# A change to a kernel

A Trainium2 kernel in raw Bass. Each change is traced through the code before it is run; then its result is given, and at the end why.

## The inputs

From the reference program:

~~~python
D_MODEL = 1024
BATCH = 1
SEQ = 512
DEPTH = 1
CHUNK = 64
N_PREV_CHUNKS = 8
BAND_CHUNKS = N_PREV_CHUNKS + 1
N_HEADS = 16
HEAD_DIM = 64
D_ATTN = N_HEADS * HEAD_DIM
D_CONV = D_MODEL
CONV_WIDTH = 3
MAX_REL = 256
D_FF = 4 * D_MODEL
N_BRANCHES = 2
EPS = 1e-6
NEG_INF = -1e30
DEPTH_2 = 2
F32 = jnp.float32
N_MIXERS = 4
GRID_W = 64
MEM_LEN = 256
NORM_EPS = 1e-6
ATT_HEADS = 16
ATT_KV_HEADS = 4
ATT_HEAD_DIM = D_MODEL // ATT_HEADS
ATT_Q_W = ATT_HEADS * ATT_HEAD_DIM
ATT_KV_W = ATT_KV_HEADS * ATT_HEAD_DIM
ROPE_THETA = 10000.0
WINDOW = 128
ATT_BLOCK = 128
NA_ROWS_MAX = 8
NA_COLS = 16
NA_QCOLS = 16
NA_KCOLS = NA_QCOLS + NA_COLS
X_HEADS = 4
X_HEAD_DIM = 128
X_W = X_HEADS * X_HEAD_DIM
HG_KEY_DIM = 128
HG_HEADS = D_MODEL // HG_KEY_DIM
HG_VAL_DIM = D_MODEL // HG_HEADS
HG_W = HG_HEADS * HG_KEY_DIM
HG_CHUNK = 16
SSM_INNER = 2 * D_MODEL
SSM_HEAD_DIM = 64
SSM_HEADS = SSM_INNER // SSM_HEAD_DIM
SSM_GROUPS = 8
SSM_HEADS_PER_GROUP = SSM_HEADS // SSM_GROUPS
def setup_inputs(seed=0):
    out = dict(first_inputs(seed))
    for name, value in second_inputs(seed + 1).items():
        if name != "x":
            out[name + "_2"] = value
    return out
def setup_inputs(seed=0):
    import zlib
    import numpy as np
    out = dict(_drawn_inputs(seed))
    spreads = {}
    factors = {'q_norm_g': 8.0,
     'k_norm_g': 8.0,
     'conv_b': 4.901,
     'b_gate': 8.0,
     'mem_norm_g_2': 4.602,
     'a_sink_2': 8.0,
     'b_lb_logits_2': 60.632,
     'ffn_conv_b_2': 4.283,
     'b_norm_g_2': 8.0}
    for name, (base, spread) in spreads.items():
        noise = np.random.default_rng([zlib.crc32(name.encode()), seed]).standard_normal(out[name].shape)
        drawn = base * np.exp(spread * noise) if base else spread * noise
        out[name] = jnp.asarray(drawn.astype(out[name].dtype))
    for name, factor in factors.items():
        out[name] = (out[name] * factor).astype(out[name].dtype)
    return out
~~~

## The kernel

This version passes the check below. Parts that the changes do not touch are left out, as marked.

~~~python
import itertools
from contextlib import ExitStack
import numpy as np
import concourse.bass as bass
from concourse import mybir
F32 = mybir.dt.float32
F32R = mybir.dt.float32r
ALU = mybir.AluOpType
ACT = mybir.ActivationFunctionType
P = 128
T = 512
D = 1024
DT = D // P
BLOCKS = T // P
# ... lines 15 to 17 left out
RING = 6
SLOT_TILES = 8
BANKS = 4
HEADS, HEAD_DIM, CHUNK, MAX_REL = 16, 64, 64, 256
FF1 = 4 * D
HALF = FF1 // P // 2
TURN = 4
P_BUFS = 2 * TURN
EXT_W = 640
MEM = 256
KV_HEADS = 4
X_HEADS = 4
FF2 = 2816 // P
HG_HEADS, HG_CHUNK = 8, 16
# ... lines 32 to 38 stand in the diff
LEAD = {*TOKENS, "up0", "memv0", "memv1", "a_in", "a_out", "ffn_in0", "b_in", "b_out", "ffn_in1"}
STAGES = [
    *[(name, BANKS, 8) for name in TOKENS], ("conv", 24, 8), ("gate", 16, 8), ("proj", 16, 8), ("out", 8, 8),
    ("up0", HALF, 8), ("down0", 8, HALF), ("up1", HALF, 8), ("down1", 8, HALF),
    ("a_in", 16, 8), *[(name, BANKS, 8) for name in MEMORY], ("a_out", 8, 12), ("ffn_in0", 2 * FF2, 8), ("ffn_out0", 8, FF2),
# ... lines 44 to 55 left out
CONST_COLS = {}
# ... lines 57 to 62 left out
CONST_W = _at
# ... lines 64 to 70 left out
class Stage:
    def __init__(self, name, cbs, kt, first_slot, first_cb, prev):
        self.name, self.cbs, self.kt = name, cbs, kt
# ... lines 74 to 76 left out
        self.free = None
    def made(self, c):
        if self.lead and c < BANKS:
            return self.first_slot + BANKS * self.kt // SLOT_TILES
        if self.kt % SLOT_TILES == 0:
            return c * (self.kt // SLOT_TILES) + self.first_slot + self.kt // SLOT_TILES
        return self.first_slot + ((c + 1) * self.kt - 1) // SLOT_TILES + 1
def place_accumulators(stages, names):
    last = {}
    for name in names:
        st = stages[name]
        st.banks, st.before = [], []
        turn = 0
        for c in range(MEM // P if name.startswith("memv") else st.cbs):
            extra = BANKS <= c < BANKS + len(WIDE.get(name, ()))
            bank = WIDE[name][c - BANKS] if extra else PLACED[name][c] if name in PLACED else turn % BANKS
# ... lines 93 to 97 left out
class Order:
    def __init__(self, eng, own):
        self.eng, self.own, self.count, self.last = eng, own, {}, None
    def wait(self):
        if self.last is not None:
            self.eng.wait_ge(*self.last)
    def __call__(self, ins, sem=None):
        sem = self.own if sem is None else sem
        ins.then_inc(sem, 1)
        self.count[sem] = self.count.get(sem, 0) + 1
        self.last = (sem, self.count[sem])
# ... lines 109 to 111 left out
class Joined:
    def __init__(self, first, tiles, second):
        self.first, self.tiles, self.second = first, tiles, second
    def __getitem__(self, index):
        _, k, cols = index
        return self.first[:, k, cols] if k < self.tiles else self.second[:, k - self.tiles, cols]
# ... lines 118 to 123 stand in the diff
    stages = {}
    slot = cb = 0
    prev = None
    for name, cbs, kt in STAGES:
        prev = stages[name] = Stage(name, cbs, kt, slot, cb, prev)
# ... lines 129 to 133 left out
    with ExitStack() as ctx:
        def sem(name):
            return ctx.enter_context(nc.semaphore(name))
        KB = 1024
        base = (nc.sbuf_base + 63) // 64 * 64
        def sb(name, shape, offset, dtype=F32):
            return nc.alloc_sbuf_tensor_at(name, [P] + list(shape), dtype, offset=base + offset)
# ... lines 141 to 144 left out
        h_hi = sb("h_hi", [DT, T], 64 * KB, F32R)
        h_lo = sb("h_lo", [DT, T], 80 * KB, F32R)
        consts = sb("consts", [CONST_W], 96 * KB)
        at = 96 * KB + -(-4 * CONST_W // 32) * 32
        masks = sb("masks", [P * len(KEEP_COLS)], at, mybir.dt.uint8)
        at += -(-P * len(KEEP_COLS) // 32) * 32
# ... lines 151 to 157 stand in the diff
                        ("lb_exp", 32), ("columns", 6), ("rstd_mem", MEM + 2)]:
            small[name] = sb(name, [n], at)
            at += -(-4 * n // 32) * 32
        for i, name in enumerate(["zero", "k_g8", "eps_d", "eps_q", "eps_v", "root_warm"]):
            small[name] = small["columns"][:, i:i + 1]
        at = (at + 511) // 512 * 512
        ROPE_AT = at
        rope = sb("rope", [2, T], at)
        ffn_tmp = sb("ffn_tmp", [2, T], at)
        at += 4 * KB
        rstd_in = sb("rstd_in", [T], at)
# ... lines 169 to 171 left out
        def ar(name, shape, kb, dtype=F32):
            return sb(name, shape, arena + int(kb * KB), dtype)
        square = ar("square", [2, T], 70)
        x_squares = ar("x_squares", [DT, T], 0)
        rms = ar("rms", [T], 74)
        rstd = ar("rstd", [T], 56)
        normed = ar("normed", [2, T], 76)
# ... lines 179 to 204 left out
        o_hi3 = Joined(ar("o_hi_x", [X_HEADS - 1, T], 84, F32R), X_HEADS - 1,
                       Joined(ar("o_hi_x3", [1, T], 24, F32R), 1, sb("o_hi_heads", [HG_HEADS, T], 80 * KB, F32R)))
        q_win = ar("q_win", [DT, T], 24)
# ... lines 208 to 217 stand in the diff
        hid_tmp = ar("hid_tmp", [FF2, T], 44)
        masks_f32 = ar("masks_f32", [MASK_W], 92)
        hg_in = [ar(f"hg_in{i}", [5, T], 24 + 10 * i) for i in range(2)]
# ... lines 221 to 236 left out
        def param(name, i=0):
            c = PARAM_COLS[name]
            return params[:, c + i:c + i + 1]
        acc = [ctx.enter_context(nc.psum_tensor(f"acc{i}", [P, T], F32)) for i in range(BANKS)]
        ps_s = [ctx.enter_context(nc.psum_tensor(f"ps_s{i}", [P, T], F32)) for i in range(2)]
        ps_t = ctx.enter_context(nc.psum_tensor("ps_t", [P, T], F32))
        ps_o = ctx.enter_context(nc.psum_tensor("ps_o", [P, T], F32))
# ... lines 244 to 247 left out
        rope_loaded = sem("rope_loaded")
# ... lines 249 to 256 left out
        slot_done = sem("slot_done")
        for s in stages.values():
            s.free = sem(f"free_{s.name}")
        place_accumulators(stages, [name for name, _, _ in STAGES if name not in TOKENS])
        banks = [*acc, *ps_s, ps_o, ps_t]
        SCORE_BANKS = [4, 5, 2, 3]
# ... lines 263 to 266 left out
        h_ready = sem("h_ready")
# ... lines 268 to 297 left out
        vt_done = sem("vt_done")
        v_ready = sem("v_ready")
        rope_half = sem("rope_half")
# ... lines 301 to 307 stand in the diff
        pv_done = sem("pv_done")
        o_taken = sem("o_taken")
        o_copied = sem("o_copied")
# ... lines 311 to 319 left out
        rope_ready = sem("rope_ready")
# ... lines 321 to 343 left out
        for pair in range(HEADS // 2):
            for t, parity in itertools.product(range(BLOCKS), range(2)):
                h, off = 2 * pair + parity, HEAD_DIM * parity
                cols, last = slice(t * P, (t + 1) * P), parity == 1 and t == BLOCKS - 1
                units1.append(Unit(
                    q=qk[off:off + HEAD_DIM, pair, cols], k=qk[off:off + HEAD_DIM, DT + pair, 0:(t + 1) * P],
                    width=(t + 1) * P, bias=toeplitz[:, parity, T - (t + 1) * P:T], scale=1.0, sink=None,
                    v=[v_tok1[:, b, h * HEAD_DIM:(h + 1) * HEAD_DIM] for b in range(t + 1)],
                    out_part=off, out_cols=(t * P, (t + 1) * P), last=last, dst=o_all[:, pair, :],
                    bank=SCORE_BANKS[2 * (t % 2) + parity], heads_bias=(h, t == 0)))
                kv = 2 * (h // 8) + parity
                lo, hi = max(0, t - 1), min(BLOCKS, t + 2)
# ... lines 356 to 362 stand in the diff
        for layer in range(2):
            for h in range(X_HEADS):
                for t in range(BLOCKS):
                    units_x[layer].append(Unit(
                        q=xq[:, h, t * P:(t + 1) * P], k=mem_k[layer][:, h, :], width=MEM, bias=small["zero"][:].to_broadcast([P, MEM]),
                        scale=float(P) ** -0.5, sink=None, v=[mem_v[layer][:, b, h * P:(h + 1) * P] for b in range(MEM // P)],
                        out_part=0, out_cols=(t * P, (t + 1) * P), last=t == BLOCKS - 1,
                        dst=o2[:, h + (0 if layer else DT), :], bank=SCORE_BANKS[t // 2], at=t % 2 * MEM))
        CONV_TILES = stages["conv"].cbs * DT // len(units1)
# ... lines 372 to 392 stand in the diff
        TOKEN_BANKS = [0, 1, 2, 3, 4, 5, 6, 0, 1, 2, 3, 4, 5, 6, 0, 1, 2, 3, 4, 5, 7, 6, 0, 1]
        token_bank = [banks[i] for i in TOKEN_BANKS]
        def token_free(i):
            before = [j for j in range(i) if TOKEN_BANKS[j] == TOKEN_BANKS[i]]
            return (stages[TOKENS[before[-1] // BLOCKS]].free, before[-1] % BLOCKS + 1) if before else None
# ... lines 398 to 405 left out
        def _(sp):
            sp.dma_start(w_raw[:, 0, :], stream[0]).then_inc(loaded[0], 16)
            for i, part in enumerate(map(slice, X_CUTS[:-1], X_CUTS[1:])):
                sp.dma_start(x_res[:, part, :], x_in[:, part, :]).then_inc(x_loaded[i], 16)
            sp.dma_start(w_raw[:, 1, :], stream[1]).then_inc(loaded[1], 16)
            sp.dma_start(consts[:], consts_in).then_inc(small_in, 16)
# ... lines 412 to 414 left out
            with sp.Fori(1, n_slots // RING, 1) as it:
                for s in range(RING):
                    sp.wait_ge(slot_done, it * RING + (s + 1 - RING))
# ... lines 418 to 430 left out
        def _(pool):
            def split(slot):
# ... lines 433 to 435 left out
                hi = w_hi[:, s, :, :].rearrange("p t n -> p (t n)")
                lo = w_lo[:, s, :, :].rearrange("p t n -> p (t n)")
                if slot in ACT_SLOTS:
                    hi_done, first = act_hi, 2 * (slot - ACT_SLOTS[0])
                else:
                    hi_done, first = hi_made, 2 * (slot - len(ACT_SLOTS) * (slot > ACT_SLOTS[0]))
                    for half in (slice(0, D // 2), slice(D // 2, D)):
                        nc.gpsimd.tensor_copy(hi[:, half], raw[:, half]).then_inc(hi_made, 1)
                pool.wait_ge(hi_done, first + 1)
                nc.gpsimd.tensor_tensor(lo[:, 0:D // 2], raw[:, 0:D // 2], f32(hi[:, 0:D // 2]), ALU.subtract).then_inc(low_half, 1)
                pool.wait_ge(hi_done, first + 2)
                nc.gpsimd.tensor_tensor(lo[:, D // 2:], raw[:, D // 2:], f32(hi[:, D // 2:]), ALU.subtract).then_inc(split_made, 1)
# ... lines 448 to 456 left out
            for i in POOL_TILES:
                y = y_all[:, i, :]
                pool.wait_ge(pool_own, 2 + (i - POOL_TILES[0]))
# ... lines 460 to 472 stand in the diff
            t_free = []
            def out_free():
                if n["copied"]:
# ... lines 476 to 482 left out
            def three_passes(st, ps, s, t, x_hi, x_lo, k, cols, done=1):
                hi, lo = w_hi[:, s, t, :], w_lo[:, s, t, :]
# ... lines 485 to 487 left out
                if t == SLOT_TILES - 1 and done:
                    mm.then_inc(slot_done, done)
            def bank_free(st, c):
                if st.before[c] is not None:
                    before, i = st.before[c]
                    pe.wait_ge(before.free, i + 1)
                elif st.name == "conv":
                    pe.wait_ge(stages["v1"].free, c + 3)
                elif st.name == "gate":
                    pe.wait_ge(s_used, n["unit"])
# ... lines 498 to 581 left out
            def transpose_v(st, c, src, blocks=BLOCKS):
                n["v"] += 1
                take_t(v_ready, n["v"])
                pe.wait_ge(st.free, c + 1)
# ... lines 586 to 588 left out
            def scores(units, j):
                if 2 * j >= len(units):
                    return
                pair, u0 = units[2 * j:2 * j + 2], n["unit"]
# ... lines 593 to 602 left out
            def attention(units, p, p_t, also, begun=False):
                u0 = n["unit"]
                def turn_both(j):
# ... lines 606 to 612 stand in the diff
                    mm.then_inc(pt_made, 2)
                def turn(i):
# ... lines 615 to 621 stand in the diff
                def weigh(j):
                    pair = units[2 * j:2 * j + 2]
                    out_free()
                    pe.wait_ge(pt_ready, u0 + 2 * j + 2)
                    if units is units1 and j == 0:
                        pe.wait_ge(stages["v1"].free, BLOCKS)
# ... lines 628 to 661 left out
            def tokens(g, x_hi, x_lo, ready, then):
                st = stages[TOKENS[g]]
                for s in range(st.slots):
                    slot = st.first_slot + s
                    pe.wait_ge(split_made, slot + 1)
                    for b in range(BLOCKS):
# ... lines 668 to 672 left out
                        for half in range(2):
# ... lines 674 to 676 left out
                            hi, lo = (w[:, slot % RING, BANKS * half:BANKS * (half + 1), :].rearrange("p t n -> p (t n)")
# ... lines 678 to 811 left out
            pe.wait_ge(rope_ready, 10)
            pe.wait_ge(st.free, XQ_FIRST - 1)
            def mem_values(st, first, end):
                for i in range(first, end):
# ... lines 816 to 821 left out
                    hi, lo = (w[:, slot % RING, BANKS * (k % 2):BANKS * (k % 2 + 1), :].rearrange("p t n -> p (t n)") for w in (w_hi, w_lo))
# ... lines 823 to 826 left out
                    if k % 2 and b == MEM // P - 1:
                        mm.then_inc(slot_done, 1)
            also = {i: [] for i in range(-2, len(units_win) + len(units_x[0]))}
            def side_step(name, i):
                if name == "a_in":
                    block_tiles(st, i, i + 1, h_hi, h_lo)
# ... lines 833 to 840 stand in the diff
                    also[turn_].append(lambda name=name, i=i: side_step(name, i))
            def mem_ready():
# ... lines 843 to 849 stand in the diff
                if k == 0:
                    pe.wait_ge(s_used, len(units1) + X_FIRST)
                lead_step(out_st, k, o_hi2, o_lo2)
            for k, turn_ in enumerate(A_OUT_TURNS):
                also[X_FIRST + turn_].append(lambda k=k: out_lead(k))
# ... lines 855 to 857 left out
            pe.wait_ge(s_used, n["unit"])
# ... lines 859 to 866 left out
            lead(st, h_hi, h_lo, waits_for(h_ready, n["h"]), halves=5)
# ... lines 868 to 1000 left out
        def _(act):
# ... lines 1002 to 1008 left out
            def post_norm(st, sq=square):
                for i in range(DT):
# ... lines 1011 to 1014 left out
                    if i < DT - 1:
                        act.wait_ge(st.free, i + 1)
                        src = y_all[:, i, :]
                    else:
                        nc.scalar.activation(small["root_warm"][:], small["eps_d"][:], ACT.Sqrt)
                        act.wait_ge(slot_done, st.made(i))
                        src = banks[st.banks[i]][:]
                    nc.scalar.activation(sq[:, i % 2, :] if i else ps_t[:], src, ACT.Square).then_inc(y_sq, 1)
                n["y"] += 1
                root(n["y"], 1.0 / D, small["eps_d"][:], BLOCKS, summed=y_sum)
            def root(sums, scale, eps, cols=T, dst=rms, summed=sq_used):
                act.wait_ge(summed, sums)
                if n["rms"]:
                    act.wait_ge(rms_used, n["rms"])
                nc.scalar.activation(dst[:, 0:cols], ps_t[:, 0:cols], ACT.Sqrt, scale=scale, bias=eps).then_inc(rms_ready, 1)
                n["rms"] += 1
            def x_half(i, gain, dst=None):
                nc.scalar.activation(h_hi[:, i, :] if dst is None else dst, x_res[:, i, :], ACT.Copy, scale=gain(i)).then_inc(x_hi_made, 1)
            def x_square(i, dst=None):
                if dst is None:
                    if i >= 2:
                        act.wait_ge(x_sq_used, (DT - 1) * (n["x"] // DT - 1) + i - 1)
                    dst = square[:, i % 2, :]
                nc.scalar.activation(dst, x_res[:, i, :], ACT.Square).then_inc(x_sq, 1)
# ... lines 1039 to 1041 left out
            def attention(units, p, p_t, also, between=None):
                u0 = n["unit"]
                def exps(i):
                    if i >= len(units):
# ... lines 1046 to 1057 stand in the diff
                def take(i):
                    u, b = units[i], (u0 + i) % TURN
                    act.wait_ge(pt_made, u0 + i + 1)
                    if u0 + i >= TURN:
                        act.wait_ge(pv_done, u0 + i // TURN * TURN)
                    nc.scalar.activation(p_t[:, b, 0:u.width], ps_t[:, 0:u.width], ACT.Copy).then_inc(pt_ready, 1)
                def take_both(j):
                    b = (u0 + 2 * j) % TURN
                    act.wait_ge(pt_made, u0 + 2 * j + 2)
                    if u0 + 2 * j >= TURN:
                        act.wait_ge(pv_done, u0 + 2 * j // TURN * TURN)
                    nc.scalar.activation(p_t[:, b:b + 2, 0:T // 2], ps_t[:].rearrange("p (u n) -> p u n", u=2), ACT.Copy).then_inc(pt_ready, 2)
                def load_bias(i):
# ... lines 1071 to 1073 left out
                    if h >= 2:
                        act.wait_ge(s_used, u0 + i - i % 2)
# ... lines 1076 to 1080 left out
                if between is not None:
                    between()
                def out_of(j):
                    if units[2 * j + 1].last:
                        act.wait_ge(pv_done, u0 + 2 * j + 2)
# ... lines 1086 to 1099 stand in the diff
                n["unit"] += len(units)
            act.dma_start(params[:], params_in).then_inc(params_loaded, 16)
            act.wait_ge(setup_done, 1)
            nc.scalar.activation(small["head_root"][:, 0:1], small["eps_d"][:], ACT.Square)
            for part, (first, end) in enumerate(zip(X_CUTS[:-1], X_CUTS[1:])):
                act.wait_ge(x_loaded[part], 16)
                if part == 0:
                    act.wait_ge(params_loaded, 16)
                for i in range(first, end):
                    nc.scalar.activation(h_hi[:, i, :], x_res[:, i, :], ACT.Copy, scale=param("norm1_g", i)).then_inc(x_hi_made, 1)
# ... lines 1110 to 1112 left out
            nc.scalar.activation(small["eps_tok"][:], small["rms_tok"][:], ACT.Square, scale=(HEAD_DIM * EPS) ** 0.5).then_inc(eps_made, 1)
# ... lines 1114 to 1118 left out
            def tok_roots(i):
# ... lines 1120 to 1122 left out
                nc.scalar.activation(small["head_root"][:, cols], small["head_sums"][:, cols], ACT.Sqrt,
                                     bias=small["eps_tok"][:, i % BLOCKS:i % BLOCKS + 1]).then_inc(tok_root, 1)
# ... lines 1125 to 1129 left out
            def take_values(g):
                for b in range(BLOCKS):
                    act.wait_ge(*token_made(BLOCKS * g + b))
                    nc.scalar.activation(v_tok1[:, b, T * (g - 4):T * (g - 3)], token_bank[BLOCKS * g + b][:], ACT.Copy,
                                         scale=small["rstd_tok"][:, b:b + 1]).then_inc(stages[TOKENS[g]].free, 1)
# ... lines 1135 to 1147 left out
            for c in range(2 * DT):
                act.wait_ge(stages["gate"].free, c + 1)
                nc.scalar.activation(gates[:, c, :], gates[:, c, :], ACT.Tanh, scale=0.5,
                                     bias=small["half_gate_b"][:, c:c + 1]).then_inc(gate_ready, 1)
# ... lines 1152 to 1171 left out
            def gelus(layer):
                for i in range(FF2):
# ... lines 1174 to 1177 left out
                    nc.scalar.activation(hid_hi[:, i, :], t_, ACT.Copy).then_inc(hid_hi_made, 1)
# ... lines 1179 to 1192 left out
            for i in range(DT):
                act.wait_ge(stages["down1"].free, i + 1)
# ... lines 1195 to 1198 left out
                nc.scalar.activation(mem_sq[:, i, :], mem[:, 2 * i:2 * i + 2, :].rearrange("p a n -> p (a n)"), ACT.Square).then_inc(x_sq, 2)
            x_root()
            n["x"] += DT
# ... lines 1202 to 1215 stand in the diff
            def take_memory(layer):
                st_ = stages[f"memv{layer}"]
                act.wait_ge(slot_done, st_.first_slot + st_.slots)
# ... lines 1219 to 1227 stand in the diff
            gelus(0)
            post_norm(stages["ffn_out0"], sq=ffn_tmp)
            next_input(lambda i: param("norm_g", 32 + i))
            st = stages["b_in"]
            v0 = 2
            def head_act(h, j, func, done):
                if 0 <= h < HG_HEADS:
                    act.wait_ge(st.free, X_HEADS + 5 * h + j + 1)
# ... lines 1236 to 1243 left out
            def head_logs(h):
                for d in range(2):
# ... lines 1246 to 1248 left out
                    nc.scalar.activation(f_, f_, ACT.Ln, scale=small["one_less"][:, i:i + 1],
                                         bias=small["lower"][:, i:i + 1]).then_inc(hg_ln, 1)
# ... lines 1251 to 1266 left out
            def head_forget(h):
                if h == HG_HEADS:
                    return
                for d, key in enumerate([hg_key_f, hg_key_b]):
# ... lines 1271 to 1274 left out
                    nc.scalar.activation(key[:], hg_in[h % 2][:, 2 + d, :], ACT.Identity, scale=small["less_one"][:, i:i + 1],
                                         bias=small["one_less"][:, i:i + 1]).then_inc(hg_key[d], 1)
# ... lines 1277 to 1282 left out
            def round_slot(h, at):
                slot = ACT_SLOTS[0] + 5 * h + at
                if slot in ACT_SLOTS:
                    s = slot % RING
                    act.wait_ge(loaded[s], 16 * (slot // RING + 1))
                    hi = w_hi[:, s, :, :].rearrange("p t n -> p (t n)")
# ... lines 1289 to 1299 left out
            for h in range(HG_HEADS):
# ... lines 1301 to 1321 left out
                nc.scalar.activation(hg_v[:].rearrange("p b n -> p (b n)"), ps_t[:], ACT.Copy).then_inc(v_ready, 1)
# ... lines 1323 to 1339 left out
            next_input(lambda i: param("norm_g", 48 + i))
            gelus(1)
            post_norm(stages["ffn_out1"], sq=ffn_tmp)
            act.wait_ge(y_rstd_spare, 1)
            nc.scalar.activation(rstd_in[:], ps_t[:], ACT.Copy).then_inc(rstd_copied, 1)
# ... lines 1345 to 1351 stand in the diff
                    step(nc.vector.tensor_copy(hi, src))
                    step.wait()
                    step(nc.vector.tensor_tensor(lo, src, f32(hi), ALU.subtract), sem_)
                else:
                    step(nc.vector.tensor_scalar(hi, src, gain, None, ALU.mult))
                    step.wait()
                    step(nc.vector.scalar_tensor_tensor(lo, src, gain, f32(hi), ALU.mult, ALU.subtract), sem_)
            def invert_rms(dst, src=rms, cols=T):
                n["rms"] += 1
                dve.wait_ge(rms_ready, n["rms"])
# ... lines 1362 to 1366 left out
            def x_rest(i, gain, dst=None, part=None):
                n["x_hi"] += 1
                dve.wait_ge(x_hi_made, n["x_hi"])
# ... lines 1370 to 1426 left out
            def scaled(st, c, dst, factor=None, rstd_of=rstd_in):
                cols = dst.shape[-1]
                dve.wait_ge(slot_done, st.made(c))
                step.wait()
                src, by = banks[st.banks[c]][:, 0:cols], rstd_of[:, 0:cols]
                if factor is None:
                    step(nc.vector.tensor_tensor(dst, src, by, ALU.mult), st.free)
                else:
                    step(nc.vector.scalar_tensor_tensor(dst, src, factor, by, ALU.mult, ALU.mult), st.free)
# ... lines 1436 to 1445 left out
            def attention(units, p, also):
                u0 = n["unit"]
                def top(i):
                    u, b = units[i], (u0 + i) % P_BUFS
                    dve.wait_ge(s_ready, u0 + i + 1 if units[i ^ 1].bank != u.bank else u0 + (i | 1) + 1)
                    if u.heads_bias is not None and u.heads_bias[1]:
                        h = u.heads_bias[0]
                        dve.wait_ge(bias_in[h % 2], 16 * (h // 2 + 1))
# ... lines 1454 to 1460 stand in the diff
                    if 2 * j >= len(units):
                        return
# ... lines 1463 to 1480 stand in the diff
                tops(0)
                tops(1)
                scales(0)
                scales(1)
                for i in range(len(units)):
# ... lines 1486 to 1498 left out
            for part, (first, end) in enumerate(zip(X_CUTS[:-1], X_CUTS[1:])):
                dve.wait_ge(x_loaded[part], 16)
# ... lines 1501 to 1529 left out
                step(nc.vector.tensor_scalar(small["neg_sink"][:], params[:, c:c + HEADS], -1.0, None, ALU.mult))
                step.wait()
                c = PARAM_COLS["b_gate"]
                step(nc.vector.tensor_scalar(small["half_gate_b"][:], params[:, c:c + 16], 0.5, None, ALU.mult))
                for d in range(2):
                    step.wait()
                    step(nc.vector.tensor_tensor(small["lower"][:, 8 * d:8 * d + 8], lb(d, 0), lb(d, 1), ALU.max))
                    for l in range(2):
                        step.wait()
                        step(nc.vector.tensor_tensor(ex(d, l), lb(d, l), small["lower"][:, 8 * d:8 * d + 8], ALU.subtract),
                             setup_done if d == 1 and l == 1 else None)
# ... lines 1541 to 1582 left out
                step(nc.vector.tensor_scalar(small["less_one"][:, 8 * d:8 * d + 8], low, 1.0, None, ALU.subtract),
                     forget_made if d else None)
# ... lines 1585 to 1661 left out
            def conv_mlp(layer, next_gain, summed=True):
                invert_rms(rstd_in)
                st = stages[f"ffn_in{layer}"]
                def conv(i):
# ... lines 1666 to 1700 left out
            for i in range(1, DT // 2):
                dve.wait_ge(x_sq, n["x"] + 2 * i + 2)
                step.wait()
                step(nc.vector.tensor_tensor(mem_sq[:, 0, :], mem_sq[:, 0, :], mem_sq[:, i, :], ALU.add))
            step.wait()
            step(nc.vector.tensor_tensor(mem_sq[:, 0, 0:MEM], mem_sq[:, 0, 0:MEM], mem_sq[:, 0, MEM:], ALU.add), x_total)
            n["x"] += DT
# ... lines 1708 to 1733 stand in the diff
                n["x_hi"] += 1
                dve.wait_ge(x_hi_made, n["x_hi"])
                step.wait()
                step(nc.vector.scalar_tensor_tensor(mem_lo[:, i, :], mem[:, i, :], param("mem_g", i), f32(mem_hi[:, i, :]),
                                                    ALU.mult, ALU.subtract), h_ready)
# ... lines 1739 to 1750 stand in the diff
                also[X_FIRST + turn_].append(lambda i=i: split_out(i, o_hi2, first_o + i + 1))
            attention(units_win + units_x[0], probs2, also)
            split_out(DT + X_HEADS - 1, o_hi2, n["o"])
            mixer_out(0)
            conv_mlp(0, lambda i: param("norm_g", 32 + i))
# ... lines 1756 to 1825 left out
            def decayed(dst, src, d, side, level, half, done=None):
                by = near_of(d, side, level)
                if half is None:
                    src, dst, by = by_chunk(src), by_chunk(dst), by.unsqueeze(2).to_broadcast([P, CHUNKS, HG_CHUNK])
                else:
                    m = 2 << level
                    pick = lambda ap: ap.rearrange("p (s x c t) -> p s x c t", x=2, c=m, t=HG_CHUNK)[:, :, half]
                    src = pick(src)
# ... lines 1834 to 1961 left out
    consts = np.concatenate([np.asarray(parts[c], np.float32) for c in CONST_COLS], 1)
# ... lines 1963 to 1967 left out
    rope = np.stack([np.cos(angle), np.sin(angle)], 1).astype(np.float32)
# ... lines 1969 to 1975 left out
    conv = [win[24 + 8 * part + i] for i in range(DT) for part in (1, 2, 0)]
# ... lines 1977 to 1979 left out
    a_in, a_out, b_out = a["a_w_in_2"][0], a["a_w_out_2"][0], a["b_w_out_2"][0]
    a_in = np.concatenate([a_in[:, cols], a_in[:, D:]], 1)
# ... lines 1982 to 1992 left out
    at = 0
    for name, cbs, kt in STAGES:
# ... lines 1995 to 2007 left out
    consts, rope, masks = shape_constants()
# ... lines 2009 to 2020 left out
~~~

## The check

Each version is built for the chip and then run in the instruction-level simulator with its race detector on. The run must end, and the outputs must be finite and agree with the reference within bounds. A version can fail by a data race, a semaphore race, a deadlock, NaN or inf, wrong values, a read of memory that it has not written, or a refusal by the build. The simulator fills memory that was never written with NaN and refuses most reads of bytes that still belong to an earlier tile.

## Change 1, to the kernel above

~~~diff
--- before.py
+++ after.py
@@ -32,7 +32,7 @@
 CHUNKS = T // HG_CHUNK
 BLOCK_CHUNKS = P // HG_CHUNK
 TOKENS = ["q0", "q1", "k0", "k1", "v0", "v1"]
-PLACED = {"conv": [0, 1] * 12, "a_in": [0, 1, 2, 3] * 3 + [0, 1, 0, 1],
+PLACED = {"conv": [0, 1] * 12, "a_in": [0, 1, 2, 3, 6, 0, 1, 2, 3, 0, 1, 2, 3, 0, 1, 0],
           "memk0": [0, 1, 0, 1], "memv0": [0, 1], "memk1": [0, 1, 0, 1], "memv1": [0, 1]}
 WIDE = {"ffn_in0": (4, 5, 6), "ffn_in1": (4, 5, 6), "a_out": (4,), "b_in": (6, 5), "b_out": (4,)}
 MEMORY = ["memk0", "memv0", "memk1", "memv1"]
@@ -118,6 +118,7 @@
 class Unit:
     def __init__(self, q, k, width, bias, scale, sink, v, out_part, out_cols, last, dst, bank, at=0, heads_bias=None):
         self.q, self.k, self.width, self.bias, self.scale, self.sink = q, k, width, bias, scale, sink
+        self.first = 3 * P - width if sink else 0
         self.v, self.out_part, self.out_cols, self.last, self.dst = v, out_part, out_cols, last, dst
         self.heads_bias, self.bank, self.at = heads_bias, bank, at
 def build(nc, stream, x_in, mem_in, consts_in, rope_in, params_in, masks_in, ext_in, out):
@@ -151,7 +152,7 @@
         params = sb("params", [PARAM_W], at)
         at += -(-4 * PARAM_W // 32) * 32
         small = {}
-        for name, n in [("half_gate_b", 16), ("lower", 16), ("one_less", 16), ("less_one", 16), ("neg_sink", 16), ("neg_max", P_BUFS), ("row_sum", P_BUFS), ("sink_exp", P_BUFS), ("inv_sum", P_BUFS),
+        for name, n in [("half_gate_b", 16), ("lower", 16), ("one_less", 16), ("less_one", 16), ("neg_sink", 16), ("neg_max", P_BUFS), ("row_sum", P_BUFS), ("inv_sum", P_BUFS),
                         ("rms_tok", BLOCKS), ("rstd_tok", BLOCKS), ("eps_tok", BLOCKS),
                         ("head_sums", 16), ("head_root", 16), ("head_inv", 16), ("decay_f", CHUNKS), ("decay_b", CHUNKS),
                         ("block_f", BLOCKS), ("block_b", BLOCKS),
@@ -208,10 +209,10 @@
         k_win = ar("k_win", [2, T], 40)
         v_win = ar("v_win", [BLOCKS, KV_HEADS * HEAD_DIM], 44)
         xq = ar("xq", [X_HEADS, T], 48)
-        probs2 = ar("probs2", [P_BUFS, 3 * P], 56)
-        probs2_t = ar("probs2_t", [TURN, 3 * P], 68)
+        probs2 = ar("probs2", [P_BUFS, 3 * P + 4], 56)
+        probs2_t = ar("probs2_t", [TURN, 3 * P], 68.25)
         mem_hi = ar("mem_hi", [DT, MEM], 16, F32R)
-        mem_lo = Joined(ar("mem_lo_first", [6, MEM], 74, F32R), 6, sb("mem_lo_last", [DT - 6, MEM], ROPE_AT, F32R))
+        mem_lo = Joined(ar("mem_lo_first", [5, MEM], 75, F32R), 5, sb("mem_lo_last", [DT - 5, MEM], ROPE_AT, F32R))
         y_all = sb("y_all", [DT, T], 64 * KB)
         hid_hi = ar("hid_hi", [FF2, T], 0, F32R)
         hid_lo = ar("hid_lo", [FF2, T], 44, F32R)
@@ -301,7 +302,6 @@
         s_ready = sem("s_ready")
         s_used = sem("s_used")
         p_ready = sem("p_ready")
-        sink_ready = sem("sink_ready")
         pn_ready = sem("pn_ready")
         pt_made = sem("pt_made")
         pt_ready = sem("pt_ready")
@@ -356,7 +356,7 @@
                 m = CONST_COLS["win_mask"] + (lo - t + 1) * P
                 units_win.append(Unit(
                     q=q_win[off:off + HEAD_DIM, pair, cols], k=k_win[off:off + HEAD_DIM, kv // 2, lo * P:hi * P],
-                    width=(hi - lo) * P, bias=consts[:, m:m + (hi - lo) * P], scale=1.0, sink=(param("sink", h), small["neg_sink"][:, h:h + 1]),
+                    width=(hi - lo) * P, bias=consts[:, m:m + (hi - lo) * P], scale=1.0, sink=(param("sink", h), small["neg_sink"][:, h:h + 1], h),
                     v=[v_win[:, b, kv * HEAD_DIM:(kv + 1) * HEAD_DIM] for b in range(lo, hi)],
                     out_part=off, out_cols=(t * P, (t + 1) * P), last=last, dst=o2[:, pair, :],
                     bank=SCORE_BANKS[2 * (t % 2) + parity]))
@@ -372,21 +372,20 @@
         conv_turn = lambda c: ((c + 1) * DT - 1) // CONV_TILES + 1
         XQ_FIRST = 13
         X_FIRST = len(units_win)
-        SIDE_TURNS = range(-2, X_FIRST - TURN)
-        side = [("a_in", i, 1.0) for i in range(XQ_FIRST * DT, stages["a_in"].cbs * DT)]
-        for layer in range(2):
-            side += [(f"memk{layer}", i, 0.53) for i in range(BANKS * DT)]
-            side += [(f"memv{layer}", i, 1.0) for i in range(DT * MEM // P)]
-        side_cost, side_at, side_end = 0.0, {}, {}
-        side_total = sum(cost for _, _, cost in side)
-        for name, i, cost in side:
-            turn_ = SIDE_TURNS[min(int(side_cost / side_total * len(SIDE_TURNS)), len(SIDE_TURNS) - 1)]
-            side_at.setdefault(turn_, []).append((name, i))
-            side_end[name, i] = turn_
-            side_cost += cost
+        SIDE = [("a_in", XQ_FIRST * DT, -2, [2, 2, 1, 2, 1, 2, 1, 2, 1, 2, 1, 1, 2, 1, 1, 2]), ("memk0", 0, 14, [3, 3, 2] * 4),
+                ("memv0", 0, 26, [1, 1, 1, 1, 1, 1, 2] * 2), ("memk1", 0, 40, [3, 3, 2] * 4), ("memv1", 0, 52, [1, 1, 2] * 4)]
+        side_at, side_end = {}, {}
+        for name, i, turn_, counts in SIDE:
+            for count in counts:
+                for _ in range(count):
+                    side_at.setdefault(turn_, []).append((name, i))
+                    side_end[name, i] = turn_
+                    i += 1
+                turn_ += 1
+        after = lambda turn_: turn_ + (turn_ % TURN != TURN - 1)
         side_done = lambda name, c: side_end[name, (c + 1) * DT - 1 if not name.startswith("memv") else DT * MEM // P - 1]
-        A_OUT_TURNS = [-2, -1, 1, 2, 3, 5, 6, 7, 9, 12, 15]
-        O_SPLIT_TURNS = [-4, -3, -2, -1, 0, 1, 2, 4, 6, 10, 14]
+        A_OUT_TURNS = [0, 1, 2, 3, 5, 6, 7, 8, 10, 13, 15]
+        O_SPLIT_TURNS = [*(8 * (k + 1) + 6 - X_FIRST for k in range(DT - 1)), 3, 6, 10, 14]
         B_IN_CUT = [19, 21, 23, *range(25, 5 * DT + 1)]
         HEAD_TILES = [0, 8, 18, 26, 36, 40]
         b_in_turn = lambda j: next(i for i, end in enumerate(B_IN_CUT) if end >= (j + 1) * DT)
@@ -460,13 +459,6 @@
                 nc.gpsimd.tensor_tensor(y, y, rstd_in[:], ALU.mult).then_inc(pool_own, 1)
                 pool.wait_ge(pool_own, 3 + (i - POOL_TILES[0]))
                 nc.gpsimd.tensor_tensor(x_res[:, i, :], x_res[:, i, :], y, ALU.add).then_inc(x_pool, 1)
-        def lagged(cbs, first, upto):
-            plan, nxt = {}, 0
-            for c in range(first, cbs + 1):
-                n_ = min(upto - nxt, upto if c == cbs else min(2, c - nxt))
-                plan[c] = list(range(nxt, nxt + n_))
-                nxt += n_
-            return plan
         @block.tensor
         def _(pe):
             n = {"sq": 0, "y": 0, "rms": 0, "v": 0, "unit": 0, "o": 0, "copied": 0, "h": 0, "x": 0}
@@ -606,7 +598,7 @@
                     take_t(pt_ready, u0 + 2 * j + 2)
                     pe.wait_ge(pn_ready, u0 + 2 * j + 2)
                     for i in range(2):
-                        src = p[:, (u0 + 2 * j + i) % P_BUFS, :]
+                        src = p[:, (u0 + 2 * j + i) % P_BUFS, units[2 * j].first:]
                         for b in range(2):
                             cols = slice((2 * i + b) * P, (2 * i + b + 1) * P)
                             mm = nc.tensor.transpose(ps_t[:, cols], src[:, b * P:(b + 1) * P], const("ident"))
@@ -615,7 +607,7 @@
                     u = units[i]
                     take_t(pt_ready, u0 + i + 1)
                     pe.wait_ge(pn_ready, u0 + i + 1)
-                    src = p[:, (u0 + i) % P_BUFS, :]
+                    src = p[:, (u0 + i) % P_BUFS, u.first:]
                     for b in range(u.width // P):
                         mm = nc.tensor.transpose(ps_t[:, b * P:(b + 1) * P], src[:, b * P:(b + 1) * P], const("ident"))
                     mm.then_inc(pt_made, 1)
@@ -833,8 +825,8 @@
                 elif name.startswith("memv"):
                     mem_values(stages[name], i, i + 1)
                 else:
-                    if name == "memk0" and i == 0:
-                        pe.wait_ge(h_ready, 4 * DT)
+                    if name == "memk0" and i < DT:
+                        pe.wait_ge(h_ready, 3 * DT + i + 1)
                     block_tiles(stages[name], i, i + 1, mem_hi, mem_lo, MEM)
             for turn_, steps in side_at.items():
                 for name, i in steps:
@@ -843,7 +835,7 @@
                 pe.wait_ge(stages["a_in"].free, stages["a_in"].cbs)
                 for name in ("memk0", "memv0"):
                     pe.wait_ge(stages[name].free, len(stages[name].banks))
-            also[X_FIRST - TURN - 1].append(mem_ready)
+            also[X_FIRST - 1].append(mem_ready)
             out_st = stages["a_out"]
             def out_lead(k):
                 pe.wait_ge(o_ready, DT + k + 1)
@@ -1046,12 +1038,10 @@
                         return
                     u, b = units[i], (u0 + i) % P_BUFS
                     act.wait_ge(s_used, u0 + i + 1)
-                    nc.scalar.activation(p[:, b, 0:u.width], p[:, b, 0:u.width], ACT.Exp, scale=-1.0,
+                    part = p[:, b, u.first:u.first + u.width + (u.sink is not None)]
+                    nc.scalar.activation(part, part, ACT.Exp, scale=-1.0,
                                          bias=small["neg_max"][:, b:b + 1],
                                          accum_out=small["row_sum"][:, b:b + 1]).then_inc(p_ready, 1)
-                    if u.sink is not None:
-                        nc.scalar.activation(small["sink_exp"][:, b:b + 1], u.sink[0], ACT.Exp,
-                                             bias=small["neg_max"][:, b:b + 1]).then_inc(sink_ready, 1)
                     if u.last:
                         load_bias(i + 1)
                         load_bias(i + 2)
@@ -1086,14 +1076,14 @@
                         nc.scalar.activation(units[2 * j + 1].dst, ps_o[:], ACT.Copy).then_inc(o_copied, 1)
                 for i in range(len(units)):
                     both = units[i - i % 2].width == units[i - i % 2 + 1].width == T // 2
+                    for later in [(4,), (4, 5), (5,), ()][i % TURN]:
+                        exps(i + later)
                     if both and i % 2 == 0:
                         take_both(i // 2)
                     elif not both:
                         take(i)
-                    if i and i % TURN == 0:
-                        out_of(i // 2 - 1)
-                    for later in [(4,), (4, 5), (5,), ()][i % TURN]:
-                        exps(i + later)
+                    if i >= TURN and i % TURN == (0 if units[i].sink is None else 2):
+                        out_of(i // TURN * 2 - 1)
                     if i in also:
                         also[i]()
                 out_of(len(units) // 2 - 1)
@@ -1202,14 +1192,14 @@
             root(n["x"] // DT, 1.0 / D, small["eps_d"][:], MEM + 2, summed=x_summed)
             quarter, st = HEAD_DIM // 2, stages["a_in"]
             for i in range(10):
-                src = q_win[:, i, :] if i < DT else k_win[:, i - DT, :]
-                act.wait_ge(st.free, i + 1)
+                act.wait_ge(slot_done, st.made(i))
                 if i >= 2:
                     act.wait_ge(rope_ready, i - 1)
+                size = float(HEAD_DIM) ** -0.5 if i < DT else 1.0
                 for a in range(0, P, quarter):
                     b = a + quarter if a % HEAD_DIM == 0 else a - quarter
-                    nc.scalar.activation(normed[a:a + quarter, i % 2, :], src[b:b + quarter, :], ACT.Copy,
-                                         scale=-1.0 if b > a else 1.0).then_inc(rope_half, 1)
+                    nc.scalar.activation(ps_s[i % 2][a:a + quarter, :], banks[st.banks[i]][b:b + quarter, :], ACT.Copy,
+                                         scale=-size if b > a else size).then_inc(rope_half, 1)
             def mem_halves(tiles):
                 for i in tiles:
                     nc.scalar.activation(mem_hi[:, i, :], mem[:, i, :], ACT.Copy, scale=param("mem_g", i)).then_inc(x_hi_made, 1)
@@ -1219,9 +1209,9 @@
                 for b in range(MEM // P):
                     nc.scalar.activation(mem_v[layer][:, b, :], banks[st_.banks[b]][:], ACT.Copy,
                                          scale=small["rstd_mem"][:, MEM + b:MEM + b + 1]).then_inc(st_.free, 1)
-            also = {i // 2: lambda i=i: mem_halves([i, i + 1]) for i in range(0, DT, 2)}
+            also = {2 * i: lambda i=i: mem_halves([i]) for i in range(DT)}
             for layer in range(2):
-                also[side_done(f"memv{layer}", 0) + 1] = lambda layer=layer: take_memory(layer)
+                also[after(side_done(f"memv{layer}", 0))] = lambda layer=layer: take_memory(layer)
             attention(units_win + units_x[0], probs2, probs2_t, also)
             post_norm(stages["a_out"])
             next_input(lambda i: param("norm_g", 16 + i))
@@ -1345,7 +1335,7 @@
         @block.vector
         def _(dve):
             step = Order(dve, dve_own)
-            n = {"y": 0, "rms": 0, "v": 0, "unit": 0, "sink": 0, "o": 0, "x": 0, "x_hi": DT}
+            n = {"y": 0, "rms": 0, "v": 0, "unit": 0, "o": 0, "x": 0, "x_hi": DT}
             def split(src, hi, lo, sem_, gain=None):
                 step.wait()
                 if gain is None:
@@ -1454,7 +1444,7 @@
                         dve.wait_ge(*step(nc.vector.memset(toeplitz[0:CHUNK, h % 2, T - CHUNK:T], NEG)))
                     if u0 + i >= P_BUFS:
                         dve.wait_ge(pt_made, u0 + i - P_BUFS + 1)
-                    step(nc.vector.tensor_tensor_reduce(p[:, b, 0:u.width], banks[u.bank][:, u.at:u.at + u.width], u.bias, -u.scale,
+                    step(nc.vector.tensor_tensor_reduce(p[:, b, u.first:u.first + u.width], banks[u.bank][:, u.at:u.at + u.width], u.bias, -u.scale,
                                                         3e38 if u.sink is None else u.sink[1], ALU.add, ALU.min,
                                                         small["neg_max"][:, b:b + 1]), s_used)
                 def scales(j):
@@ -1463,18 +1453,19 @@
                     b = (u0 + 2 * j) % P_BUFS
                     total, inverse = small["row_sum"][:, b:b + 2], small["inv_sum"][:, b:b + 2]
                     dve.wait_ge(p_ready, u0 + 2 * j + 2)
-                    if units[2 * j].sink is not None:
-                        n["sink"] += 2
-                        dve.wait_ge(sink_ready, n["sink"])
-                        step(nc.vector.tensor_tensor(total, total, small["sink_exp"][:, b:b + 2], ALU.add))
-                        step.wait()
                     step(nc.vector.reciprocal(inverse, total))
                     step.wait()
                     for i in range(2):
-                        part = p[:, b + i, 0:units[2 * j + i].width]
+                        u = units[2 * j + i]
+                        part = p[:, b + i, u.first:u.first + u.width]
                         step(nc.vector.tensor_scalar(part, part, inverse[:, i:i + 1], None, ALU.mult), pn_ready)
                 def tops(j):
                     if 2 * j < len(units):
+                        if units[2 * j].sink is not None:
+                            b, h = (u0 + 2 * j) % P_BUFS, units[2 * j].sink[2]
+                            if u0 + 2 * j >= P_BUFS:
+                                dve.wait_ge(pt_made, u0 + 2 * j - P_BUFS + 2)
+                            step(nc.vector.tensor_copy(p[:, b:b + 2, 3 * P], small["neg_sink"][:, h:h + 2]))
                         top(2 * j)
                         top(2 * j + 1)
                 step.wait()
@@ -1708,26 +1699,25 @@
             invert_rms(rstd_in)
             invert_rms(small["rstd_mem"], cols=MEM + 2)
             st = stages["a_in"]
-            plan = lagged(XQ_FIRST, 1, 10)
+            dve.wait_ge(rope_loaded, 16)
+            for part in range(2):
+                step.wait()
+                step(nc.vector.tensor_tensor(rope[:, part, :], rope[:, part, :], rstd_in[:], ALU.mult))
             for c in range(XQ_FIRST):
                 if c < 10:
-                    scaled(st, c, q_win[:, c, :] if c < DT else k_win[:, c - DT, :],
-                           float(HEAD_DIM) ** -0.5 if c < DT else None)
+                    dst, turned = q_win[:, c, :] if c < DT else k_win[:, c - DT, :], ps_s[c % 2][:]
+                    dve.wait_ge(rope_half, 4 * (c + 1))
+                    step.wait()
+                    step(nc.vector.scalar_tensor_tensor(dst, banks[st.banks[c]][:], float(HEAD_DIM) ** -0.5 if c < DT else 1.0,
+                                                        rope[:, 0, :], ALU.mult, ALU.mult), st.free)
+                    step.wait()
+                    step(nc.vector.tensor_tensor(turned, turned, rope[:, 1, :], ALU.mult))
+                    step.wait()
+                    step(nc.vector.tensor_tensor(dst, dst, turned, ALU.add), rope_ready)
                 elif c < 12:
                     feat_v(st, c, v_feat)
                 else:
                     scaled(st, c, xq[:, c - 12, :])
-                for i in plan.get(c, []):
-                    dst, turned = q_win[:, i, :] if i < DT else k_win[:, i - DT, :], normed[:, i % 2, :]
-                    if i == 0:
-                        dve.wait_ge(rope_loaded, 16)
-                    dve.wait_ge(rope_half, 4 * (i + 1))
-                    step.wait()
-                    step(nc.vector.tensor_tensor(turned, turned, rope[:, 1, :], ALU.mult))
-                    step.wait()
-                    step(nc.vector.tensor_tensor(dst, dst, rope[:, 0, :], ALU.mult))
-                    step.wait()
-                    step(nc.vector.tensor_tensor(dst, dst, turned, ALU.add), rope_ready)
                 if 10 <= c < 12:
                     tok_v(v_win[:, :, (c - 10) * P:(c - 9) * P])
             def mem_rest(i):
@@ -1739,12 +1729,12 @@
             also = {i: [] for i in range(len(units_win) + len(units_x[0]))}
             also[0].append(lambda: dve.wait_ge(mem_loaded, 16))
             for i in range(DT):
-                also[i // 2].append(lambda i=i: mem_rest(i))
+                also[2 * i + 1].append(lambda i=i: mem_rest(i))
             for c in range(XQ_FIRST, st.cbs):
-                also[side_done("a_in", c) + 1].append(lambda c=c: scaled(st, c, xq[:, c - 12, :]))
+                also[after(side_done("a_in", c))].append(lambda c=c: scaled(st, c, xq[:, c - 12, :]))
             for layer in range(2):
                 for c in range(BANKS):
-                    also[side_done(f"memk{layer}", c) + 1].append(
+                    also[after(side_done(f"memk{layer}", c))].append(
                         lambda layer=layer, c=c: scaled(stages[f"memk{layer}"], c, mem_k[layer][:, c, :], rstd_of=small["rstd_mem"]))
             first_o = n["o"]
             for i, turn_ in enumerate(O_SPLIT_TURNS):
~~~

### Trace

1. The hunks, in order.
- `PLACED["a_in"]`: a new list of banks, with column 4 in bank 6 (`ps_o`).
- `Unit.first`: an offset of 3P - width for units with a sink.
- `small`: `sink_exp` removed.
- `probs2` rows grow to 388, `probs2_t` moves to 68.25, and `mem_lo` splits 5 and 3.
- `sink_ready` is dropped, and the sink tuple gains `h`.
- `SIDE`, `after`, `A_OUT_TURNS` and `O_SPLIT_TURNS` are new schedules; `lagged` is removed.
- PE: transposes start at `first`, the `h_ready` waits become staged, and `mem_ready` moves to turn 63.
- ACT: one Exp covers the sink column, `exps` goes before `take`, `out_of` moves, rotated halves go into `ps_s`, and the memory steps are respaced.
- DVE: a sink copy in `tops`, RoPE factors multiplied by `rstd_in`, and RoPE read directly from the accumulators.

2. Space. `probs2` is 8 * 388 * 4 = 12416 bytes, from 56 KiB to 68.125 KiB. `probs2_t` is 6144 bytes, from 68.25 to 74.25. `mem_lo_first` is 5 KiB, from 75 to 80. The other three tiles take 3 KiB of the 4 KiB at `ROPE_AT`. `rms` holds 74 to 76, but both `invert_rms` calls read it before `mem_rest` and before any `take`. `rope` is read only by DVE, before `mem_rest`. `normed` (76 to 80) no longer carries the rotation. No overlap is live.

3. Banks of `a_in`. The list has 16 entries: 0,1,2,3,6,0,1,2,3,0,1,2,3,0,1,0. Column 5 reuses bank 0 after column 0, column 15 after column 13, and `memk0` column 0 after column 15. Does bank 6 clash with attention? PE waits `pe.wait_ge(st.free, XQ_FIRST - 1)`, which is 12, before the window attention, and column 4 needs only 5. The earlier `ps_o` contents fed `o_all`, which the preceding projections consumed. Closed.

4. Rotation through `ps_s`. ACT waits `slot_done` for column i, reads its bank and writes `ps_s[i % 2]` in four 32-partition pieces. DVE waits `rope_half >= 4 * (c + 1)` before touching either bank. For c=0 that is 4, for c=5 24, for c=9 40. ACT at i=2 waits `rope_ready >= 1`, and at i=9 `rope_ready >= 8`, so the buffer's last reader has finished. Neighbouring columns sit in different banks, so ACT on c+1 and DVE on c do not collide. PE scores into banks 4 and 5 come after `pe.wait_ge(rope_ready, 10)`.

5. Legality of those operands. The Trainium skill's PSUM page allows at most one PSUM tensor input per VectorE instruction. The three instructions read bank plus `rope`, `turned` plus `rope`, and `dst` plus `turned`: one PSUM input each. All writes to PSUM are fp32. Partition starts are 0, 32, 64 and 96.

6. Values. The new result is q*s*(cos*rstd) + rot(q)*s*(sin*rstd), equal to the old one. The sign is still negative where `b > a`, and s is 1/8 only for i below 8. `step.wait()` separates each dependent DVE pair, including the second `rope` write and its first reader. `st.free` still rises once per column.

7. Sink column. Width 384 gives `first` 0, and width 256 gives 128, so both end at column 384. Exp reads through 384 inclusive. The column holds -sink; scale -1 and bias `neg_max` give exp(sink - max), and `accum_out` adds it in fp32. `row_sum` therefore equals the old total. Both units of a pair share t, so `units[2 * j].first` fits `turn_both`. Heads are h and h+1, matching `neg_sink[:, h:h + 2]`. Units without a sink keep `first` 0 and no extra column.

8. Is the sink copy ordered before ACT? The copy increments `dve_own`; the following `top(2 * j)` increments `s_used`, on which ACT waits. The copy and the increment are on one engine, with no wait for the copy between. The PSUM page gives VectorE's queue as strict FIFO and says an engine-attached update fires on completion. It does not say outright that the second completion implies the first. With an in-order queue a finding is unlikely, but this edge stays the least explicit. For reuse, `pt_made >= u0 + 2 * j - 6` follows the old unit's Exp through `p_ready` and `pn_ready`, so overwriting is safe.

9. Schedule sums. `a_in` counts total 24 over turns -2 to 13; `memk0` is 32 over 14 to 25; `memv0` 16 over 26 to 39; `memk1` 32 over 40 to 51; `memv1` 16 over 52 to 63. Each matches its stage. Columns 13, 14, 15 end at turns 2, 7, 13, and DVE takes them at 3, 7, 14. `memk0` columns end at 16, 19, 22, 25 and are taken at 17, 19, 23, 26. PE's bank 0 wait at turn 14 needs DVE step 14, which needs only PE turn 13's side work.

10. Memory split. ACT writes tile i at 2i, DVE finishes it at 2i+1, and PE needs tiles 0 to 2 at turn 14, 3 to 5 at 15, 6 and 7 at 16. `h_ready` 3*DT+i+1 covers exactly tile i. Tile 7 is ready at DVE step 15. The placement of `mem` is left out, so its longer life cannot be checked against other arrays.

11. Does `mem_ready` at turn 63 come too late for scores of cross units issued ahead? `memk0` needed `a_in.free` 16 at turn 14, `memv0` needed `memk0.free` 4 by its second block, and `memk1` needed both `memv0` frees by its second column, from turn 43. PE has thus already observed every writer. Closed without the explicit wait.

12. Output steps. Splits are at 14, 22, ..., 62, then 67, 70, 74, 78: eleven, with the twelfth after attention. ACT copies output pair k at i = 8(k+1)+2, through `out_of(i // TURN * 2 - 1)`: i=10 gives j=3, units 6 and 7. Index 64 has no sink and gives j=31, units 62 and 63. `o_hi2` is declared in left-out lines; the first split at 14 follows `scaled` of column 15 in the same list, so the last `a_in` reads are finished. `out_lead` 7, 8, 9, 10 at X+8, 10, 13, 15 follow splits at X+3, 6, 10, 14. `memv1` ends at 63, ACT takes it at 63, and PE's first lead is at 64.

13. Can `exps` before `take` lock? ACT at i=1 now needs tops of 5 and 6 before `take(1)`. The score banks of units 4 to 7 are freed by the two initial `tops`, so those scores can be issued early. At i=10, ACT takes unit 10 before copying `ps_o`, so PE must transpose unit 10 before weighing units 8 and 9. PE's main loop (628 to 661) is left out, so no cycle is shown, and none is excluded. The `take` waits move in whole groups of four, which suits transposes running ahead of weighing.

14. Weighing. No printed line gives a fault. The riskiest printed access is Exp's read of column 384, closed by the in-order DVE queue ahead of `s_used`; the remaining doubt is a lock in the unseen PE loop, then a hidden overlap with `mem` or `o_hi2`. The forecast is a pass.

Verdict before the run: it passes the check (chance of passing: 73 in 100).

### Result

The version failed with a data race.

~~~text
PsumBankConflict: PSUM bank conflict (core 0): DVE READ(acc3) and the earlier PE WRITE(acc3) both use PSUM bank 3, partitions 0-31, and nothing orders them: the earlier instruction is PE instruction #4532 and engine DVE is only synchronized with PE instructions through #4522.
Prior Instruction I-8059 :  PE Matmult out=[dt.float32@acc3_set+256:[[512, 128], [1, 128]]] in=[dt.float32@k_win_119_set+65792:[[1024, 64], [1, 128]], dt.float32@q_win_118_set+262272:[[4096, 64], [1, 128]]] start_tensor_calc=True stop_tensor_calc=True tile_size=(64, 128) tile_position=(64, 0)  update:S[s_ready]++1
Current Instruction I-18996 : DVE TensorTensor wait:S[v_ready]>=2 out=[dt.float32@xq_121_set:[[2048, 128], [1, 512]]] in=[dt.float32@acc3_set:[[512, 128], [1, 512]], dt.float32@rstd_in_81_set:[[512, 128], [1, 512]]] op=AluOpType.mult  update:S[free_a_in]++1
~~~

## Trying a fix

The message names a PE score matmul into `acc3` and DVE's read of `acc3` into `xq`. The operand offsets give the matmul as pair 0, t=1, parity 1, the third key block (columns 256 to 384); `SCORE_BANKS[3]` is bank 3. The read has `xq` offset 0, so it is `scaled` of `a_in` column 12. The new `PLACED["a_in"]` puts column 12 in bank 3; the old list had it in bank 0. Before the scores PE waits for `st.free` only up to `XQ_FIRST - 1`, 12, which covers columns 0 to 11. Scores can therefore overwrite column 12 before its thirteenth `free`. Step 3 missed this. The repair can keep column 12 out of banks 2 and 3. Waiting for 13 would also order it, but DVE reaches column 12 only after `tok_v` of column 11, whose PE transposes sit in left-out lines. Bank 1 needs no such wait. Columns 10 and 11 and bank 6's column 4 are covered by 12.

~~~diff
--- before.py
+++ after.py
@@ -33,5 +33,5 @@
 BLOCK_CHUNKS = P // HG_CHUNK
 TOKENS = ["q0", "q1", "k0", "k1", "v0", "v1"]
-PLACED = {"conv": [0, 1] * 12, "a_in": [0, 1, 2, 3, 6, 0, 1, 2, 3, 0, 1, 2, 3, 0, 1, 0],
+PLACED = {"conv": [0, 1] * 12, "a_in": [0, 1, 2, 3, 6, 0, 1, 2, 3, 0, 1, 2, 1, 0, 1, 0],
           "memk0": [0, 1, 0, 1], "memv0": [0, 1], "memk1": [0, 1, 0, 1], "memv1": [0, 1]}
 WIDE = {"ffn_in0": (4, 5, 6), "ffn_in1": (4, 5, 6), "a_out": (4,), "b_in": (6, 5), "b_out": (4,)}
~~~

Bank 3 now ends with column 8 and bank 2 with column 11, both inside the wait for 12. Column 12 waits for column 10, `free` 11, which needs no score. Column 14, from turn 3, waits for column 12, `free` 13, which DVE raises before its attention; columns 13 and 15 keep their predecessors. The remaining risk is a fault this race hid, in the shifted attention turns, the output splits or a left-out array. Chance of passing: 70 in 100.

The patched version passed the check.

The run confirms that moving `a_in` column 12 to bank 1 removes the conflict; the patched version was not run on a chip. It cures the fault by placement: PE can still score into bank 3 before DVE reads column 12, but the column now lies in bank 1, which no score uses. It gives up one entry of the new bank list, and column 14 now waits for column 12 where it waited for column 10. That a wait for 13 might have stalled rests on left-out lines.

## Why change 1 failed

The deciding rule is an ordering per PSUM bank and quadrant: two engines that touch one bank and quadrant need an order between them, whatever the columns. It comes from the Trainium skill's PSUM page, and the simulator applies it. The counts come from the code.

Before the change, column 12 sat in bank 0, which no score uses, and column 11, in bank 3, was covered by the count of 12.

A chip would be harmed: the score can overwrite column 12 before it is read, and the same page gives an error and wrong data when two engines use one bank and quadrant together.

The trace in hindsight. The forecast was wrong. Step 3 copied the list of 16 banks correctly, then followed only column 4 and the reuses among projection columns. It quoted the wait for 12 but applied it to "column 4 needs only 5", and never set it against the columns in the score banks.

Step 4 repeated the gap: it dealt with the scores into banks 4 and 5 and left out banks 2 and 3 of `SCORE_BANKS`.

Setting the columns in those two banks (2, 3, 7, 8, 11, 12) against a count of 12 would have shown that column 12 needs 13.

Step 14 therefore ranked the wrong access as riskiest. The schedule counts in step 9 hold on recount. Step 13 speaks of `take(1)`, which is not called in the window attention: units 0 and 1 there both have width 256, so `take_both(0)` takes them at i=0, after `exps(4)`. Its doubt about the PE loop did not lead to a fault: the patched version keeps that order and passes.

To carry over. When a bank list for a projection changes, compare each column's bank with the banks that the next phase writes, and check that the first write of that phase to each shared bank is ordered after the last read of the projection there. Where a counted wait gives that order, it must count past the highest column in a shared bank; another wait may give it as well.
